# A change to a kernel

A Trainium2 kernel in Tile. Each change is traced through the code before it is run; then its result is given, and at the end why.

## The inputs

From the reference program:

~~~python
D_MODEL = 1024
BATCH = 1
SEQ = 1024
DEPTH = 1
CHUNK = 64
EPS = 1e-6
RWKV_HEAD = 64
RWKV_HEADS = 8
RWKV_WIDTH = RWKV_HEADS * RWKV_HEAD
DECAY_LORA = 64
ICLR_LORA = 64
GATE_LORA = 128
GN_EPS = 64e-5
MLSTM_HEADS = 4
MLSTM_DK = 64
MLSTM_DV = 128
MLSTM_QK = MLSTM_HEADS * MLSTM_DK
MLSTM_WIDTH = MLSTM_HEADS * MLSTM_DV
CONV_WIDTH = 4
GATE_SOFTCAP = 15.0
MIX_WIDTH = RWKV_WIDTH + MLSTM_WIDTH
RWKV_COLS = 3 * RWKV_WIDTH + DECAY_LORA + ICLR_LORA + GATE_LORA
MLSTM_COLS = 2 * MLSTM_QK + 2 * MLSTM_WIDTH + 2 * MLSTM_HEADS
IN_COLS = RWKV_COLS + MLSTM_COLS
N_GROUPS = 4
EXPERTS_PER_GROUP = 8
N_EXPERTS = N_GROUPS * EXPERTS_PER_GROUP
TOP_K = 2
D_EXPERT = 256
kernel_name = 'hybrid_rwkv7_mlstm_hmoe_block'
~~~

The reference program's inputs, by name, type and shape:

~~~text
x: float32 [1, 1024, 1024]
c: float32 [1, 1024]
ada_w: float32 [1, 1024, 6144]
ada_b: float32 [1, 6144]
mix_norm_w: float32 [1, 1024]
w_in: float32 [1, 1024, 3336]
rwkv_mu: float32 [1, 1792]
rwkv_w0: float32 [1, 512]
rwkv_w_up: float32 [1, 64, 512]
rwkv_a0: float32 [1, 512]
rwkv_a_up: float32 [1, 64, 512]
rwkv_g_up: float32 [1, 128, 512]
rwkv_k_k: float32 [1, 512]
rwkv_k_a: float32 [1, 512]
rwkv_r_k: float32 [1, 8, 64]
rwkv_gn_w: float32 [1, 512]
rwkv_gn_b: float32 [1, 512]
mlstm_conv_w: float32 [1, 4, 512]
mlstm_conv_b: float32 [1, 512]
mlstm_i_b: float32 [1, 4]
mlstm_f_b: float32 [1, 4]
mlstm_hn_w: float32 [1, 512]
w_out: float32 [1, 1024, 1024]
ffn_norm_w: float32 [1, 1024]
moe_w_group: float32 [1, 1024, 4]
moe_b_group: float32 [1, 4]
moe_w_router: float32 [1, 1024, 32]
moe_b_router: float32 [1, 32]
moe_w_gate: float32 [1, 32, 1024, 256]
moe_w_up: float32 [1, 32, 1024, 256]
moe_w_down: float32 [1, 32, 256, 1024]
final_norm_w: float32 [1024]
~~~

## The kernel

This version passes the check below. Parts that the changes do not touch are left out, as marked.

~~~python
from contextlib import ExitStack
import math
import concourse.bass as bass
import concourse.tile as tile
from concourse import mybir
from concourse._compat import with_exitstack
from concourse.masks import make_identity
F32 = mybir.dt.float32
F32R = mybir.dt.float32r
BF16 = mybir.dt.bfloat16
I32 = mybir.dt.int32
AF = mybir.ActivationFunctionType
ALU = mybir.AluOpType
AX = mybir.AxisListType
PSUM = bass.MemoryType.PSUM
DRAM = bass.MemoryType.DRAM
P = 128
D = 1024
S = 1024
KD = D // P
NT = S // P
T = 64
NC = S // T
SH = 512
CU = SH // T
# ... lines 26 to 29 left out
def f32(n):
    return max(4 * n, 256) / 2400.0
def f1(n):
    return n / 2400.0
LAT = dict(split=3.56, split2=1.5, fetch=4.0, job=1.5, prep0=2.5, prep1=3.06, prep2=11.15, v=0.11, lev1=1.06, lev2=0.35, lev3=1.09, lev4=0.9,
           s1=0.63, s2=0.85, s3=0.51, post1=12.11, post2=5.87, vcm=2.41, gates=20.0, d1=5.0, d2=2.14, d3=0.8, d4=13.0, solve=34.0,
# ... lines 36 to 40 left out
class Block:
    def __init__(self, ctx, tc, aps):
# ... lines 43 to 45 left out
        self.const = ctx.enter_context(tc.tile_pool(name="const", bufs=1))
        self.dram = ctx.enter_context(tc.tile_pool(name="dscr", bufs=1, space=DRAM))
        self.img = {}
        self.psum = ctx.enter_context(tc.tile_pool(name="psum", bufs=1, space=PSUM))
    def tp(self, shape=(P, 512)):
        return self.psum.tile(list(shape), F32, tag="tp", name="tp", bufs=3)
    def lane(self, j):
        return self.psum.tile([P, 512], F32, tag=f"lane{j}", name="lane", bufs=1)
# ... lines 54 to 56 left out
    def identity(self):
        self.ident = self.const.tile([P, P], F32, name="ident")
        make_identity(self.nc, self.ident)
    def constants(self):
# ... lines 61 to 63 left out
        with self.tc.tile_pool(name="ctmp", bufs=1, side="right") as tmp:
# ... lines 65 to 126 left out
    def silu_c(self, tmp):
        nc = self.nc
        pt = self.tp()
        nc.tensor.transpose(pt[:, :KD], self.crow, self.ident[:KD, :KD])
        ch = tmp.tile([P, 2, KD], F32, name="chalf")
        nc.vector.tensor_scalar(ch[:, 0], pt[:, :KD], 0.5, None, op0=ALU.mult)
        nc.scalar.activation(ch[:, 1], ch[:, 0], AF.Tanh)
        self.csil = self.const.tile([P, KD], F32, name="csil")
        nc.vector.scalar_tensor_tensor(self.csil, ch[:, 1], 1.0, ch[:, 0], op0=ALU.add, op1=ALU.mult)
    def columns(self, tmp):
# ... lines 137 to 139 left out
        pt = self.tp()
        nc.tensor.transpose(pt[:, :n], rows, self.ident[:n, :n])
# ... lines 142 to 160 left out
    def rsqrt(self, eng, pool, x, tag, bufs=2):
# ... lines 162 to 169 left out
    def ada_first(self, pool):
# ... lines 171 to 185 left out
        for q in range(4):
            with self.tc.high_priority(offset=20000):
                acc = pool.tile([P, 2, n], F32, tag="adq", name="ada_acc", bufs=3)
                for k in range(KD):
                    w = ws[8 * q + k]
                    cs = self.csil[:, k:k + 1]
                    if k < KV:
                        t = pool.tile([P, 2, n], F32, tag="adp", name="ada_p", bufs=3)
                        nc.scalar.activation(t, w, AF.Copy, scale=cs)
# ... lines 195 to 219 left out
    def ada_rest(self, pool):
# ... lines 221 to 240 left out
        pt = self.tp()
        nc.tensor.transpose(pt[0:32, 0:P], self.modc.rearrange("p q k -> p (q k)"), self.ident)
# ... lines 243 to 262 left out
    def h_first(self, hpool, pool, xs):
# ... lines 264 to 268 left out
        with self.tc.high_priority(offset=40000):
            nc.vector.tensor_scalar(s[:, 1], s[:, 0], 1.0 / D, 1e-6, op0=ALU.mult, op1=ALU.add)
            self.rsqrt(nc.vector, pool, s[:, 1], "xrs4", 1)
            for i, t in enumerate(xs):
                if i % 2:
                    nc.scalar.activation(t, t, AF.Copy, scale=s[:, 1, i:i + 1])
# ... lines 275 to 277 left out
        for k in range(KD):
            pt = self.tp()
            for j in range(4):
                nc.tensor.transpose(pt[:, j * P:(j + 1) * P], xs[j][:, k * P:(k + 1) * P], self.ident)
            nc.scalar.copy(xT[:, k], pt)
        self.h_tiles(hpool)
        def close(k):
            hi, lo = self.hT
            sc, bi = self.avm[:, k:k + 1], self.shm[:, k:k + 1]
            nc.scalar.activation(hi[:, k], xT[:, k], AF.Identity, bias=bi, scale=sc)
# ... lines 288 to 290 left out
    def h_second(self, hpool, pool):
# ... lines 292 to 302 left out
        for k in range(KD):
            pt = self.tp()
            for j in range(4):
                nc.tensor.transpose(pt[:, j * P:(j + 1) * P], xs[j][:, k * P:(k + 1) * P], self.ident)
            sc, bi = self.avm[:, k:k + 1], self.shm[:, k:k + 1]
            v = pool.tile([P, SH], F32, tag="hv", name="hv", bufs=1)
            nc.scalar.activation(hi[:, k], pt, AF.Identity, bias=bi, scale=sc)
# ... lines 310 to 313 left out
    def y_split(self, k, t, cs=slice(0, SH)):
        hi, lo = (x[:, k, cs] for x in self.hT)
        self.nc.scalar.copy(hi, t)
# ... lines 317 to 380 left out
    def split_w(self, raw, q, pool=None):
# ... lines 382 to 386 left out
        nc.scalar.copy(hi, raw)
        (nc.gpsimd if q else nc.vector).tensor_tensor(lo, raw, hi.bitcast(F32), op=ALU.subtract)
        return hi, lo
    def shift_out(self, ps, mu_i, out, h):
# ... lines 391 to 394 left out
        nc.scalar.activation(out, ps, AF.Copy, scale=omu)
# ... lines 396 to 417 left out
    def lora_gd(self, pool, h, ps):
        gd = pool.tile([P, SH], F32, tag="gd", name="gd", bufs=2)
        self.shift_out(ps, 13, gd, h)
        self.nc.scalar.activation(gd, gd, AF.Tanh, scale=0.5)
# ... lines 422 to 436 left out
    def add(self, gen, last=False):
# ... lines 438 to 481 left out
        job.at = b.weave.now + LAT['fetch']
# ... lines 483 to 531 left out
EL, OL = slice(0, T), slice(T, P)
# ... lines 533 to 543 left out
    def tile(self, name, shape, bufs=1, tag=None):
        return self.b.sp.tile([P] + list(shape), F32, tag=tag or name, name=name, bufs=bufs)
def ch(t):
# ... lines 547 to 594 left out
def unit_prep(u):
# ... lines 596 to 600 left out
    nc.scalar.activation(sq, k, AF.Square, scale=col['rwkv_k_k'][:, p:p + 1])
    yield 0, LAT['prep0']
    sw = tile("sw", [SH], bufs=1)
    aa = tile("aa", [SH], bufs=1)
    ps = self.tp()
    nc.tensor.matmul(ps, self.wa[EL, p * P:(p + 1) * P], wd[EL], start=True, stop=True)
    nc.scalar.activation(sw, ps, AF.Tanh, bias=half['rwkv_w0'][:, p:p + 1], scale=0.5)
    nc.vector.tensor_scalar(sw, sw, 0.5, 0.5, op0=ALU.mult, op1=ALU.add)
    ps = self.tp()
    nc.tensor.matmul(ps, self.wa[OL, p * P:(p + 1) * P], wd[OL], start=True, stop=True)
    nc.scalar.activation(aa, ps, AF.Tanh, bias=half['rwkv_a0'][:, p:p + 1], scale=0.5)
    pn = self.tp()
    for i in range(IU):
        nc.tensor.matmul(pn[:, 2 * i:2 * i + 2], sq[:, i * P:(i + 1) * P], self.headsel, start=True, stop=True)
    nrm = tile("nrm", [2 * IU], bufs=2)
    nc.vector.tensor_scalar(nrm, pn[:, 0:2 * IU], 1e-24, None, op0=ALU.max)
    self.rsqrt(nc.vector, self.sp, nrm, "nrs")
    cs = tile("cs", [SH], bufs=2)
    nc.vector.tensor_tensor_scan(cs, self.cmask, sw, 0.0, op0=ALU.mult, op1=ALU.add)
    Wp = tile("Wp", [CU, T + 1])
    nc.gpsimd.memset(Wp[:, :, 0:1], 1.0)
    Ei = tile("Ei", [SH], tag="sw", bufs=1)
    nc.scalar.activation(Wp[:, :, 1:], ch(cs), AF.Exp, scale=-EXPH)
    nc.scalar.activation(Ei, cs, AF.Exp, scale=EXPH)
    WT = tile("WT", [CU], bufs=2)
    nc.gpsimd.tensor_copy(WT, Wp[:, :, T])
    yield 2 * f32(512) + 0.8, LAT['prep1']
    pt = self.tp()
    for j in range(IU):
        for e, es in ((0, EL), (1, OL)):
            nc.tensor.matmul(pt[es, j * P:(j + 1) * P], nrm[:, 2 * j + e:2 * j + e + 1].to_broadcast([P, T]), self.ident,
                             start=True, stop=True)
    kk = tile("kk", [SH])
    nc.vector.scalar_tensor_tensor(kk, k, half['rwkv_k_k'][:, p:p + 1], pt, op0=ALU.mult, op1=ALU.mult)
    yield f32(512), 0
    yield lambda: u.jobs[1].done
    r = u.r
    AR = tile("AR", [CU, 2, T], bufs=2)
    nc.gpsimd.tensor_tensor(AR[:, :, 1, :], ch(r), Wp[:, :, 1:], op=ALU.mult)
    nc.vector.scalar_tensor_tensor(AR[:, :, 0, :], ch(kk), -2.0, Wp[:, :, 0:T], op0=ALU.mult, op1=ALU.mult)
    BK = tile("BK", [CU, 2, T])
    nc.vector.scalar_tensor_tensor(kk, aa, 1.0, kk, op0=ALU.add, op1=ALU.mult)
    nc.vector.tensor_scalar(aa, aa, half['rwkv_k_a'][:, p:p + 1], col['oka'][:, p:p + 1], op0=ALU.mult, op1=ALU.add)
    nc.vector.tensor_tensor(k, k, aa, op=ALU.mult)
    for e, es in ((0, EL), (1, OL)):
        (nc.gpsimd if e else nc.vector).tensor_tensor(BK[es, :, e, :], ch(kk[es]), ch(Ei[es]), op=ALU.mult)
        nc.vector.tensor_tensor(BK[es, :, 1 - e, :], ch(k[es]), ch(Ei[es]), op=ALU.mult)
    nc.vector.scalar_tensor_tensor(r, r, col['rwkv_r_k'][:, p:p + 1], k, op0=ALU.mult, op1=ALU.mult)
    yield 0, LAT['prep2']
    G = [tile(f"G{e}", [CU, P], bufs=2) for e in range(2)]
    mb = self.mask.rearrange("p a t -> p (a t)").unsqueeze(1).to_broadcast([P, 4, P])
    for c4 in range(CU // 4):
        for e, es in ((0, EL), (1, OL)):
            pt = self.tp()
            for j in range(4):
                c = c4 * 4 + j
                nc.tensor.matmul(pt[:, j * P:(j + 1) * P], BK[es, c].rearrange("p a t -> p (a t)"),
                                 AR[es, c].rearrange("p a t -> p (a t)"), start=True, stop=True)
            nc.vector.tensor_tensor(G[e][:, c4 * 4:c4 * 4 + 4, :], pt.rearrange("p (a t) -> p a t", t=P), mb,
                                    op=ALU.mult)
            yield f32(512), 0
    F = self.dram.tile([T, 2, CU, T], F32, tag="dF", name="dF", bufs=2)
    with self.tc.high_priority(offset=20000):
        for e, es in ((0, EL), (1, OL)):
            nc.sync.dma_start(F[:, e], G[e][es, :, 0:T])
    pn = self.tp()
    for i in range(IU):
        nc.tensor.matmul(pn[:, 2 * i:2 * i + 2], r[:, i * P:(i + 1) * P], self.headsel, start=True, stop=True)
    bon = tile("bon", [IU, 2], bufs=2)
    nc.vector.tensor_copy(bon.rearrange("p i e -> p (i e)"), pn[:, 0:2 * IU])
    yield 0.8, 0
    BKT = tile("BKT", [CU, P], bufs=2)
    for c4 in range(CU // 4):
        pt = self.tp()
        for j in range(4):
            nc.tensor.transpose(pt[:, j * P:(j + 1) * P], BK[:, c4 * 4 + j].rearrange("p a t -> p (a t)"), self.ident)
        nc.scalar.copy(BKT[:, c4 * 4:c4 * 4 + 4, :], pt.rearrange("p (a t) -> p a t", t=P))
        yield f32(512), 0
    u.G, u.AR, u.WT, u.BKT, u.bon, u.F = G, AR, WT, BKT, bon, F
def unit_rest(u):
    self, nc, p, h, tile, col = u.b, u.b.nc, u.p, u.h, u.tile, u.b.col
    G, bon = u.G, u.bon
# ... lines 683 to 688 stand in the diff
        pt = self.tp((P, 4, 2, T))
        for j in range(nw):
            w = w0 + j
            nc.tensor.transpose(pt[:, j].rearrange("p a t -> p (a t)"), v[:, w * T:w * T + P], self.ident)
        ne = min(4, CU - w0)
        if ne > 0:
            nc.scalar.copy(UV[0][T:P, w0:w0 + ne, :], pt[T:P, 0:ne, 0, :])
        j0 = 1 if w0 == 0 else 0
        nc.scalar.copy(UV[1][0:T, w0 + j0 - 1:w0 + nw - 1, :], pt[0:T, j0:nw, 1, :])
        if ne > 0:
            i0 = w0 // 2
# ... lines 700 to 713 stand in the diff
    N16 = tile("N16", [16, 16])
    QP = 8 * CU
    RL = 2 * CU * T
    EC = 2 * CU
    for b in range(4):
        src = bass.AP(tensor=F.tensor, offset=F.offset + 16 * b * (RL + 1), ap=[[T, EC], [RL, 16], [1, 16]])
        nc.sync.dma_start(N16[b * EC:(b + 1) * EC], src)
    XD = tile("XD", [16, 2, 16])
    nc.gpsimd.memset(XD[0:QP, :, 0], 0.0)
    nc.gpsimd.memset(bass.AP(tensor=XD.tensor, offset=XD.offset, ap=[[XD.ap[0][0], QP], [33, 16]]), 1.0)
    tmp = tile("Xt", [16, 16])
    for i in range(14, -1, -1):
        n = 15 - i
        t = tmp[0:QP, 0:n, 0:n]
        nc.vector.tensor_tensor(t, N16[0:QP, i, i + 1:].unsqueeze(1).to_broadcast([QP, n, n]),
                                XD[0:QP, i + 1:, 0, i + 1:].rearrange("p j c -> p c j"), op=ALU.mult)
        nc.vector.tensor_reduce(XD[0:QP, i, 0, i + 1:], t, axis=AX.X, op=ALU.add)
    nc.gpsimd.tensor_copy(XD[0:QP, :, 1], XD[0:QP, :, 0].rearrange("p i j -> p j i"))
    X16 = tile("X16", [CU, 32])
    D16 = tile("D16", [CU, 32])
    RI = EC * 32
    im = self.img[u.no % 2]
    for b in range(4):
        dst = bass.AP(tensor=im.tensor, offset=im.offset + b * 32 * RI + 16 * (b % 2),
                      ap=[[32, EC], [RI, 32], [1, 16]])
        nc.sync.dma_start(dst, XD[b * EC:(b + 1) * EC].rearrange("p i x j -> p (i x) j"))
    for xd, t_ in ((1, D16), (0, X16)):
        nc.sync.dma_start(t_.rearrange("p c j -> p (c j)"),
                          bass.AP(tensor=im.tensor, offset=im.offset + xd * RI,
                                  ap=[[RI // 2, 2], [2 * RI, T], [1, RI // 2]]))
    u.X16, u.D16 = X16, D16
def unit_levels(u):
    self, nc, p, h, tile, col = u.b, u.b.nc, u.p, u.h, u.tile, u.b.col
    G, X16, D16 = u.G, u.X16, u.D16
    gsl = [slice(32 * g, 32 * g + 32) for g in range(4)]
    pt = self.tp((P, CU, 32))
    for c in range(CU):
        for g in range(4):
            bl = g % 2
            nc.tensor.matmul(pt[gsl[g], c, :], G[g // 2][gsl[g], c, bl * 32:bl * 32 + 32], D16[gsl[g], c, :],
                             start=True, stop=True, tile_position=(32 * g, 32 * g))
    X = tile("X", [CU, T], bufs=2)
    nc.gpsimd.memset(X, 0.0)
    T1 = tile("T1", [CU, 32])
    nc.vector.tensor_tensor(T1, pt, self.ll16.unsqueeze(1).to_broadcast([P, CU, 32]), op=ALU.mult)
    yield 1.0, LAT['lev1']
    pd = self.tp((P, CU, 32))
    for c in range(CU):
        for g in range(4):
            nc.tensor.matmul(pd[gsl[g], c, :], X16[gsl[g], c, :], T1[gsl[g], c, :], start=True, stop=True,
                             tile_position=(32 * g, 32 * g))
    D32 = tile("D32", [CU, 32])
    nc.vector.tensor_tensor(D32, pd, D16, op=ALU.add)
    for g in range(4):
        bl = g % 2
        nc.vector.transpose(X[gsl[g], :, 32 * bl:32 * bl + 32], D32[gsl[g]])
    yield 1.05, LAT['lev2']
    pt = self.tp((P, CU, 32))
    for c in range(CU):
        for e in range(2):
            o = e * T
            nc.tensor.matmul(pt[o + 32:o + 64, c, :], G[e][o:o + 32, c, 32:64], D32[o:o + 32, c, :],
                             start=True, stop=True, tile_position=(o, o + 32))
    T2 = tile("T2", [CU, 32], tag="T1")
    for e in range(2):
        o = e * T
        nc.scalar.copy(T2[o + 32:o + 64], pt[o + 32:o + 64])
    yield 0.4, LAT['lev3']
    pt = self.tp((P, CU, 32))
    for c in range(CU):
        for e in range(2):
            o = e * T
            nc.tensor.matmul(pt[o:o + 32, c, :], T2[o + 32:o + 64, c, :], X[o + 32:o + 64, c, 32:64],
                             start=True, stop=True, tile_position=(o + 32, o))
    for e in range(2):
        o = e * T
        nc.scalar.copy(X[o:o + 32, :, 32:64], pt[o:o + 32])
    yield 0.7, LAT['lev4']
    u.X = X
    gn = u.gn = tile("gn", [2, P], bufs=2)
    nc.sync.dma_start(gn[:, 0], bcast_rows(self.a['rwkv_gn_w'][:, p * P:(p + 1) * P], P))
# ... lines 795 to 801 stand in the diff
    else:
        st = self.state[p]
    Y = tile("Y", [IU, 2, T], bufs=2)
    py = self.psum.tile([P, 2, 8, T], F32, tag="y", name="py", bufs=1)
    for c in range(CU):
        o = (c % 2) * T
# ... lines 808 to 828 stand in the diff
            nc.tensor.matmul(pp[EL], BKT[:, c, 0:T], UV[0][:, c, :], start=True, stop=True)
            nc.tensor.matmul(pp[OL], BKT[:, c, T:P], UV[1][:, c, :], start=True, stop=True)
            sn = tile("st", [T], bufs=3) if c < CU - 1 else tile(f"stf{p}", [T])
            nc.vector.scalar_tensor_tensor(sn, pp, WT[:, c:c + 1], sW, op0=ALU.mult, op1=ALU.add)
        for e, es in ((0, EL), (1, OL)):
            nc.tensor.matmul(py[o:o + T, e, i, :], G[e][:, c, T:P], UV[e][:, c, :], start=False, stop=True)
        if not (h == 1 and c == CU - 1):
            st = sn
        yield 0.44, LAT['s3']
    if h == 0:
        self.state[p] = st
    yv = py[:, :, 0:IU, :]
    sm = tile("gsm", [2, IU])
    nc.vector.tensor_reduce(sm, yv, axis=AX.X, op=ALU.add)
    nc.vector.tensor_scalar(sm, sm, -1.0 / T, None, op0=ALU.mult)
    nc.vector.tensor_tensor(Y.rearrange("p i e v -> p e i v"), yv, sm.unsqueeze(3).to_broadcast([P, 2, IU, T]), op=ALU.add)
    u.Y = Y
def unit_post(u):
    self, nc, p, h, tile, col = u.b, u.b.nc, u.p, u.h, u.tile, u.b.col
    Y, bv = u.Y, u.bv
    bs = slice(h * SH, h * SH + SH)
    gd = self.gd[h]
    G2 = 2 * IU
    Yf = Y.rearrange("p i e v -> p (i e) v")
    y2 = tile("y2", [G2, T])
    nc.scalar.activation(y2, Yf, AF.Square)
    vr = tile("gvr", [G2])
    nc.vector.tensor_reduce(vr, y2, axis=AX.X, op=ALU.add)
    nc.vector.tensor_scalar(vr, vr, 1.0 / T, 64e-5, op0=ALU.mult, op1=ALU.add)
    self.rsqrt(nc.vector, self.sp, vr, "nrs")
    nc.vector.tensor_tensor(Yf, Yf, vr.unsqueeze(2).to_broadcast([P, G2, T]), op=ALU.mult)
    Yw = Y.rearrange("p i e v -> p i (e v)")
    gn = u.gn
    gw = gn[:, 0].unsqueeze(1).to_broadcast([P, IU, P])
    gb = gn[:, 1].unsqueeze(1).to_broadcast([P, IU, P])
    bvw = bv.rearrange("p i e v -> p i (e v)")
    nc.gpsimd.tensor_tensor(bvw, bvw, gb, op=ALU.add)
    nc.vector.tensor_tensor(Yw, Yw, gw, op=ALU.mult)
    nc.vector.tensor_tensor(Yw, Yw, bvw, op=ALU.add)
    yield 0, LAT['post1']
    pg = self.tp()
    for j in range(IU):
        nc.tensor.matmul(pg[:, j * P:(j + 1) * P], gd[:, j * P:(j + 1) * P], self.gu[:, p * P:(p + 1) * P],
                         start=True, stop=True)
    nc.vector.tensor_tensor(Yw, Yw, pg.rearrange("p (a t) -> p a t", t=P), op=ALU.mult)
    yield f32(512), LAT['post2']
    pt = self.tp()
    for j in range(IU):
        nc.tensor.transpose(pt[:, j * P:(j + 1) * P], Yw[:, j, :], self.ident)
    yt = tile("yt", [SH], tag="y2")
    nc.scalar.copy(yt, pt)
    if u.no < 7:
        nc.sync.dma_start(self.yTd[p * P:(p + 1) * P, bs], yt)
    else:
        self.y_late = yt
    yield f32(512), 0
QCOL, VCOL, OCOL, GCOL = 1792, 2304, 2816, 3328
QOP = 1024
def mlstm_jobs(self, pool, h):
    nc = self.nc
    hs = slice(h * SH, (h + 1) * SH)
    def qk(j):
        def f(ps):
            cw, cb = self.half['mlstm_conv_w'], self.half['mlstm_conv_b']
            u3 = self.u3[:, j]
            o = pool.tile([P, SH], F32, tag="qko", name="qko", bufs=2)
            tap = lambda i: cw[:, i * 4 + j:i * 4 + j + 1]
            nc.scalar.activation(o, ps, AF.Identity, bias=cb[:, j:j + 1], scale=tap(3))
            for s in (1, 2, 3):
                nc.vector.scalar_tensor_tensor(o[:, s:], ps[:, 0:SH - s], tap(3 - s), o[:, s:],
                                               op0=ALU.mult, op1=ALU.add)
            if h == 0:
                nc.vector.tensor_copy(u3, ps[:, SH - 3:])
            else:
                for s in (1, 2, 3):
                    nc.vector.scalar_tensor_tensor(o[:, 0:s], u3[:, 3 - s:3], tap(3 - s), o[:, 0:s],
                                                   op0=ALU.mult, op1=ALU.add)
            sg = pool.tile([P, SH], F32, tag="qks", name="qks", bufs=1)
            nc.scalar.activation(sg, o, AF.Tanh)
            nc.vector.scalar_tensor_tensor(o, sg, 1.0, o, op0=ALU.add, op1=ALU.mult)
            nc.sync.dma_start(self.qod[j * P:(j + 1) * P, hs], o)
        return f
    def v(j):
        def f(ps):
            o = pool.tile([P, SH], F32, tag="qko", name="vcm", bufs=2)
            nc.scalar.copy(o, ps)
            yield 0, LAT['vcm']
            pt = self.tp()
            for i in range(4):
                nc.tensor.transpose(pt[:, i * P:(i + 1) * P], o[:, i * P:(i + 1) * P], self.ident)
            t = pool.tile([P, 4, P], F32, tag="qks", name="vtm", bufs=1)
            nc.scalar.copy(t, pt.rearrange("p (a d) -> p a d", d=P))
# ... lines 921 to 923 left out
    def o_(j):
        def f(ps):
            o = pool.tile([P, SH], F32, tag="qko", name="osg", bufs=2)
            hn = self.half['mlstm_hn_w'][:, j:j + 1]
            nc.scalar.activation(o, ps, AF.Tanh, scale=0.5)
# ... lines 929 to 952 left out
def mlstm_gates(self, pool, h):
    nc = self.nc
    gt = pool.tile([36, SH], F32, name="gt")
    def out(ps):
        nc.scalar.activation(gt, ps[0:36], AF.Tanh, bias=self.gb, scale=1.0 / 15.0)
# ... lines 958 to 964 left out
    nc.scalar.activation(u, gt[F], AF.Exp, scale=-15.0)
# ... lines 966 to 997 left out
    nc.scalar.activation(m, m, AF.Exp, scale=-1.0)
# ... lines 999 to 1002 left out
    pt = self.tp((P, 3, IU, 4))
    for q, src in enumerate((g, wk, m)):
        for i in range(IU):
            nc.tensor.transpose(pt[:, q, i, :], src[:, i, :], self.ident[0:4, 0:4])
# ... lines 1007 to 1011 left out
def mlstm_chunk(self, i, pool):
# ... lines 1013 to 1037 left out
    for e, es in ((0, EL), (1, OL)):
        ps = self.tp((P, 2, P))
        for a in range(2):
            nc.tensor.matmul(ps[:, a, :], k[es, a], q[es, a], start=True, stop=True)
# ... lines 1042 to 1045 left out
    for a in range(2):
        nc.tensor.transpose(ps[:, a].rearrange("p e t -> p (e t)"), k[:, a], self.ident)
# ... lines 1048 to 1055 left out
    for e, es in ((0, EL), (1, OL)):
        num = self.tp((P, 2, 129))
        for a in range(2):
            h = 2 * a + e
            nc.tensor.matmul(num[:, a, :], E[:, h, :], vt[:, h, :], start=True, stop=False)
            nc.tensor.matmul(num[:, a, :], qh[es, a], C[es, a, :], start=False, stop=True)
        y = pool.tile([P, 2, 129], F32, tag=f"mnv{e}", name="mnv", bufs=1)
        nc.scalar.copy(y, num)
        nv.append(y)
        yield 4 * f32(129), 0
    if i < NT - 1:
        pc = self.tp((P, 2, 129))
        for e, es in ((0, EL), (1, OL)):
            for a in range(2):
                nc.tensor.matmul(pc[es, a, :], kw[:, a, e, :], vt[:, 2 * a + e, :], start=True, stop=True)
        Cn = self.const.tile([P, 2, 129], F32, tag="mC", name="mC", bufs=2)
        for a in range(2):
            nc.vector.scalar_tensor_tensor(Cn[:, a], C[:, a], wiB[:, a, P - 1:P], pc[:, a], op0=ALU.mult, op1=ALU.add)
# ... lines 1074 to 1092 left out
    pt = self.tp((P, 4, P))
    for e in range(2):
        y = nv[e]
        for a in range(2):
            h = 2 * a + e
            nc.tensor.transpose(pt[:, h, :], y[:, a, 0:128], self.ident)
    yT = pool.tile([P, 4, P], F32, tag="myT", name="myT", bufs=1)
    nc.vector.tensor_tensor(yT, pt, og, op=ALU.mult)
# ... lines 1101 to 1107 left out
SL = 112
# ... lines 1109 to 1128 left out
def router_x(self, pool):
# ... lines 1130 to 1148 left out
    while xs:
        h, j, t = xs.pop(0)
        pt = self.tp()
        for i in range(4):
            nc.tensor.transpose(pt[:, i * P:(i + 1) * P], t[:, i, :], self.ident)
        xT = pool.tile([P, SH], F32, tag="lxt", name="lxt", bufs=2)
        nc.scalar.copy(xT, pt)
# ... lines 1156 to 1158 left out
def out_jobs(self, pool, h):
    nc = self.nc
    ahead = []
    def out(j):
        js = slice(j * P, (j + 1) * P)
        def f(ps):
# ... lines 1165 to 1181 left out
            for i in range(4):
                nc.tensor.transpose(pt[:, i * P:(i + 1) * P], o[:, i * P:(i + 1) * P], self.ident)
            xs = pool.tile([P, 4, P], F32, tag="qko" if h else "qks", name="x2", bufs=2 if h else 1)
            nc.scalar.copy(xs, pt.rearrange("p (i d) -> p i d", d=P))
# ... lines 1186 to 1206 left out
def out_setup(self, pool):
    nc = self.nc
    sel = pool.tile([4, 3, P], F32R, name="sel")
    for q in range(3):
        nc.vector.tensor_copy(sel[:, q], self.ident[0:4, q + 1:q + 2].to_broadcast([4, P]))
# ... lines 1212 to 1215 left out
    nc.scalar.copy(hi, raw)
    nc.vector.tensor_tensor(lo, raw, hi.bitcast(F32), op=ALU.subtract)
    yield 0, LAT['rows']
    for q, t in ((0, self.shf), (2, self.gf)):
        for b in range(2):
# ... lines 1221 to 1224 left out
            nc.scalar.copy(t[:, bs], pt)
# ... lines 1226 to 1230 left out
def route_setup(self, pool):
# ... lines 1232 to 1248 left out
    nc.vector.tensor_tensor(self.tris, self.tri, self.ident, op=ALU.subtract)
# ... lines 1250 to 1264 left out
def first_max(self, pool, v, n, tag):
# ... lines 1266 to 1269 left out
    nc.vector.tensor_reduce(m[:, 0], v, axis=AX.X, op=ALU.max)
    nc.vector.tensor_tensor(o, v, mb(0), op=ALU.is_equal)
    nc.vector.tensor_tensor(o, o, self.desc[:, 0:n].unsqueeze(1).to_broadcast([P, 4, n]), op=ALU.mult)
    nc.vector.tensor_reduce(m[:, 1], o, axis=AX.X, op=ALU.max)
    nc.vector.tensor_tensor(o, o, mb(1), op=ALU.is_equal)
    return m[:, 0], o
def route(self, h, pool):
# ... lines 1277 to 1280 left out
    nc.vector.tensor_reduce(rs, self.ss[:, h], axis=AX.X, op=ALU.add)
    nc.scalar.activation(rs, rs, AF.Sqrt, bias=self.eps[:, 0:1], scale=1.0 / D)
# ... lines 1283 to 1294 left out
    nc.vector.tensor_reduce(sel, t, axis=AX.X, op=ALU.add)
# ... lines 1296 to 1311 left out
    pr = self.psum.tile([P, 4, 32], F32, tag="ch", name="prk", bufs=1)
    for i in range(4):
        n = 4 * h + i
        for j in range(n):
            nc.tensor.matmul(pr[:, i], self.onesb, self.M[:, j], start=(j == 0), stop=False)
        nc.tensor.matmul(pr[:, i], self.tris, self.M[:, n], start=(n == 0), stop=True)
# ... lines 1318 to 1322 left out
    tt(rk.rearrange("p (i k) e -> p i k e", k=2), O2, pr.unsqueeze(2).to_broadcast([P, 4, 2, 32]), op=ALU.mult)
    nc.vector.tensor_reduce(rank, rk, axis=AX.X, op=ALU.add)
    R = pool.tile([P, 8, P], F32R, tag="rR", name="rR", bufs=1)[:, :, 0:SL]
    for q in range(0, 8, 4):
        tt(R[:, q:q + 4], self.slot.unsqueeze(1).to_broadcast([P, 4, SL]), rank[:, q:q + 4].unsqueeze(2).to_broadcast([P, 4, SL]), op=ALU.is_equal)
    yield 0.05 * (16 * h + 10), LAT['e4']
    pt = self.tp()
    for q in range(8):
        nc.tensor.matmul(pt[0:SL, 0:32], R[:, q, :], OT.rearrange("p i k e -> p (i k) e")[:, q], start=(q == 0), stop=(q == 7))
# ... lines 1332 to 1335 left out
    nc.vector.tensor_reduce(c(0), ex, axis=AX.X, op=ALU.add)
# ... lines 1337 to 1346 left out
    def weights():
        pt = self.tp((P, 2, 32))[0:SL]
        for q in range(8):
            nc.tensor.matmul(pt, R[:, q, :].bitcast(F32), OW[:, q], start=(q == 0), stop=(q == 7))
# ... lines 1351 to 1360 left out
    nc.vector.tensor_reduce(pf, rk, axis=AX.X, op=ALU.add)
# ... lines 1362 to 1365 left out
def moe_counts(self):
    nc, c = self.nc, self.const
    pr = self.psum.tile([P, 32], F32, tag="ch", name="pcnt", bufs=1)
    for j in range(NT):
        nc.tensor.matmul(pr, self.onesb, self.M[:, j, :], start=(j == 0), stop=(j == NT - 1))
    self.cnt = c.tile([P, 32], F32, name="cnt")
    nc.vector.tensor_copy(self.cnt, pr)
# ... lines 1373 to 1390 left out
def moe_split(self, e, qs, engs=None):
# ... lines 1392 to 1394 left out
    for n, q in enumerate(qs):
        src = (a, b)[q // 2][:, 2 * (q % 2):2 * (q % 2) + 2].rearrange("p k f -> p (k f)")
        h, l = (self.ms.tile([P, D], F32R, tag="w" + v, name="w" + v, bufs=HB) for v in "hl")
        nc.scalar.copy(h, src)
# ... lines 1399 to 1408 left out
def moe_turn(self, t, n):
    pt = self.tp((P, n, P))[:, :, 0:SL]
    for j in range(n):
        self.nc.tensor.transpose(pt[:, j, :], t[:, j * P:(j + 1) * P], self.ident[0:SL, 0:SL])
    return pt
def moe_turn_x(self, xt, h):
    pt = self.tp((P, 4, P))[:, :, 0:SL]
    v = xt[:, h * 512:h * 512 + 512].rearrange("s (k p w) -> s k w p", w=2, p=P)
    for j in range(4):
        self.nc.tensor.transpose(pt[:, j, :], v[:, j // 2, j % 2], self.ident[0:SL, 0:SL])
    return pt
def pair(self, pool, tag, n, bufs=1):
    return tuple(pool.tile([P, n, P], F32R, tag=tag + v, name=tag + v, bufs=bufs)[:, :, 0:SL] for v in "hl")
def high(self, hl, src, bs=slice(None)):
    self.nc.scalar.copy(hl[0][:, bs], src)
# ... lines 1424 to 1438 left out
def moe_act(self, pool, act):
    a = pool.tile([P, 2, SL], F32, tag="a", name="a", bufs=2)
    self.nc.scalar.copy(a, moe_turn(self, act, 2))
    return a
def moe_down(self, a, e):
    d = self.slots[e % len(self.slots)][2]
    y = self.psum.tile([P, 2, 512], F32, tag="y", name="yd", bufs=1)[0:SL]
# ... lines 1446 to 1449 left out
def moe_y(self, pool, py, cw, ys=None):
# ... lines 1451 to 1457 left out
def moe_ysplit(self, ys, n, eng):
    nc = self.nc
    h, l = (self.ms.tile([P, D], F32R, tag="w" + v, name="w" + v, bufs=HB)[0:SL] for v in "hl")
    for b in range(D // n):
        bs = slice(b * n, b * n + n)
        nc.scalar.copy(h[:, bs], ys[:, bs])
# ... lines 1464 to 1468 left out
def moe_start(self):
# ... lines 1470 to 1472 left out
    for j in range(3):
        t = self.ms.tile([P, D], F32, name=f"xt{j}")[0:SL]
        nc.scalar.copy(t, self.rrow[0:SL, 0, 0, 3:4].to_broadcast([SL, D]))
# ... lines 1476 to 1535 left out
    py = self.moe_down(a, 31)
# ... lines 1537 to 1564 left out
def final_sum(self, yl, k, j, ps=None):
    i, b = k // 2, k % 2
    if ps is None:
        q = k % 6
        ps = self.tp() if q < 3 else self.lane(q - 4) if q > 3 else self.psum.tile([P, 512], F32, tag="ch", name="fs", bufs=1)
# ... lines 1570 to 1586 left out
def final_scale(self, i):
# ... lines 1588 to 1590 left out
    nc.scalar.activation(s[:, 1:2], s[:, 0:1], AF.Sqrt, bias=self.eps[:, 0:1], scale=1.0 / D)
def final_out(self, i):
# ... lines 1593 to 1597 left out
    else:
        nc.scalar.activation(x, x, AF.Copy, scale=s)
        nc.gpsimd.tensor_tensor(x, x, self.fw, op=ALU.mult)
    nc.sync.dma_start(self.a['out'].rearrange("b s d -> (b s) d")[i * P:(i + 1) * P, :], x)
def overflow(self, pool, last):
# ... lines 1603 to 1607 left out
    one = pool.tile([P, 32], F32, name="ov1")
    nc.vector.memset(one, 1.0)
    inc = pool.tile([P, 32], F32, name="inc")
    nc.vector.tensor_tensor_scan(inc, one, nov, 0.0, op0=ALU.mult, op1=ALU.add)
# ... lines 1612 to 1630 left out
    with tc.For_i(0, nt, 1):
# ... lines 1632 to 1644 left out
        nc.vector.tensor_reduce(c(0), m, axis=AX.X, op=ALU.add)
        nc.vector.tensor_tensor(m, m, nov, op=ALU.mult)
        nc.vector.tensor_reduce(c(1), m, axis=AX.X, op=ALU.add)
# ... lines 1648 to 1652 left out
        nc.vector.tensor_reduce(c(4), m, axis=AX.X, op=ALU.add)
# ... lines 1654 to 1692 left out
def build(ctx, tc, aps):
# ... lines 1694 to 1705 left out
    with tc.tile_pool(name="st", bufs=1, reuse_waits="tile") as st:
        b.identity()
        b.columns_load(st, True)
        b.columns_load(st, False)
        xs = [b.load_x(st, i, 4) for i in range(4)]
        ada = b.ada_first(st)
        parts = []
        for q in range(4):
            next(ada)
            for j in range(EN[q], EN[q + 1]):
                pool = (st, None)[j < 2]
                parts.append([b.split_w(r, i, pool) for i, r in enumerate(b.fetch_w(b.a['w_in'], EARLY[j], P, pool))])
        b.silu_c(st)
        b.constants()
        b.h_first(hp, st, xs)
        b.columns(st)
        py = b.psum.tile([P, 2, 512], F32, tag="y", name="pe", bufs=1)
# ... lines 1723 to 1737 left out
    if True:
# ... lines 1739 to 1761 left out
        def misc():
            b.images(sp)
            with tc.tile_pool(name="g0", bufs=1, **right) as pool:
                yield 'gates'
                yield from mlstm_gates(b, pool, 0)
            with tc.tile_pool(name="ad", bufs=1, **right) as pool:
                yield 'ada'
                yield from b.ada_rest(pool)
            with tc.tile_pool(name="lx", bufs=1, **right) as pool:
                yield 'rx'
                yield from router_x(b, pool)
            with tc.tile_pool(name="h1", bufs=1, **right) as pool:
                yield 'h'
                yield from b.h_second(hp, pool)
            with tc.tile_pool(name="at0", bufs=1, **right) as pool:
# ... lines 1777 to 1781 left out
            with tc.tile_pool(name="g1", bufs=1, **right) as pool:
# ... lines 1783 to 1785 left out
            with tc.tile_pool(name="at1", bufs=1, **right) as pool:
# ... lines 1787 to 1808 left out
        def routes():
# ... lines 1810 to 1818 left out
            with tc.tile_pool(name="ob", bufs=1, reuse_waits="tile") as ob:
# ... lines 1820 to 1846 left out
        with left:
            with tc.tile_pool(name="me", bufs=1, reuse_waits="tile") as me:
# ... lines 1849 to 1879 left out
~~~

## The check

Each version is built for the chip and then run in the instruction-level simulator with its race detector on. The run must end, and the outputs must be finite and agree with the reference within bounds. A version can fail by a data race, a semaphore race, a deadlock, NaN or inf, wrong values, a read of memory that it has not written, or a refusal by the build. The simulator fills memory that was never written with NaN and refuses most reads of bytes that still belong to an earlier tile. Tile gives a tile its slot at its first write; tiles of one tag take their slots in the order in which the code first writes them, while other ready work may be reordered; a deadlock over slots is found when the kernel is built.

## Change 1, to the kernel above

~~~diff
--- before.py
+++ after.py
@@ -683,6 +683,8 @@
     yield lambda: u.jobs[2].done
     v = u.v
     UV = [tile(f"UV{e}", [CU, T], bufs=2) for e in range(2)]
+    nc.gpsimd.memset(UV[0][EL], 0.0)
+    nc.gpsimd.memset(UV[1][OL], 0.0)
     bv = tile("bv", [IU, 2, T], bufs=2)
     for w0 in range(0, CU + 1, 4):
         nw = min(4, CU + 1 - w0)
@@ -700,14 +702,7 @@
             nc.vector.tensor_tensor(bv[:, i0:i0 + 2], pt[:, 1:4:2],
                                     bon[:, i0:i0 + 2].unsqueeze(3).to_broadcast([P, 2, 2, T]), op=ALU.mult)
         yield nw * f32(P), LAT['v']
-    AV = tile("AV", [CU, T], bufs=2)
-    pt = self.tp((P, CU, T))
-    for c in range(CU):
-        nc.tensor.matmul(pt[EL, c, :], G[0][OL, c, 0:T], UV[0][OL, c, :], start=True, stop=True)
-        nc.tensor.matmul(pt[OL, c, :], G[1][EL, c, 0:T], UV[1][EL, c, :], start=True, stop=True)
-    nc.scalar.copy(AV, pt)
-    yield 16 * f32(64), 0
-    u.UV, u.bv, u.AV = UV, bv, AV
+    u.UV, u.bv = UV, bv
 def unit_solve(u):
     self, nc, p, h, tile, col = u.b, u.b.nc, u.p, u.h, u.tile, u.b.col
     F = u.F
@@ -795,7 +790,7 @@
     nc.sync.dma_start(gn[:, 1], bcast_rows(self.a['rwkv_gn_b'][:, p * P:(p + 1) * P], P))
 def unit_scan(u):
     self, nc, p, h, tile, col = u.b, u.b.nc, u.p, u.h, u.tile, u.b.col
-    G, AR, WT, BKT, UV, AV, X = u.G, u.AR, u.WT, u.BKT, u.UV, u.AV, u.X
+    G, AR, WT, BKT, UV, X = u.G, u.AR, u.WT, u.BKT, u.UV, u.X
     if h == 0:
         st = tile("st", [T], bufs=3)
         nc.gpsimd.memset(st, 0.0)
@@ -808,21 +803,23 @@
         i = c // 2
         last = h == 1 and c == CU - 1
         pc = self.psum.tile([P, T], F32, tag="ch", name="pr", bufs=1)
-        nc.tensor.matmul(pc[EL], AR[EL, c, 0, :], st[EL], start=True, stop=True)
-        nc.tensor.matmul(pc[OL], AR[OL, c, 0, :], st[OL], start=True, stop=True)
+        nc.tensor.matmul(pc[EL], G[0][:, c, 0:T], UV[0][:, c, :], start=True, stop=False)
+        nc.tensor.matmul(pc[OL], G[1][:, c, 0:T], UV[1][:, c, :], start=True, stop=False)
+        nc.tensor.matmul(pc[EL], AR[EL, c, 0, :], st[EL], start=False, stop=True)
+        nc.tensor.matmul(pc[OL], AR[OL, c, 0, :], st[OL], start=False, stop=True)
         R = tile("R", [T], bufs=2)
-        nc.vector.tensor_tensor(R, pc, AV[:, c, :], op=ALU.add)
+        nc.scalar.copy(R, pc)
         for e, es in ((0, EL), (1, OL)):
             nc.tensor.matmul(py[o:o + T, e, i, :], AR[es, c, 1, :], st[es], start=True, stop=False)
         if not last:
             sW = tile("sW", [T], bufs=2)
             nc.gpsimd.tensor_scalar(sW, st, WT[:, c:c + 1], None, op0=ALU.mult)
-        yield 0.44, LAT['s1']
+        yield 0.7, LAT['s1']
         pu = self.psum.tile([P, T], F32, tag="ch", name="pu", bufs=1)
         nc.tensor.matmul(pu[EL], X[EL, c, :], R[EL], start=True, stop=True)
         nc.tensor.matmul(pu[OL], X[OL, c, :], R[OL], start=True, stop=True)
-        nc.vector.tensor_copy(UV[0][EL, c, :], pu[EL])
-        nc.vector.tensor_copy(UV[1][OL, c, :], pu[OL])
+        nc.scalar.copy(UV[0][EL, c, :], pu[EL])
+        nc.scalar.copy(UV[1][OL, c, :], pu[OL])
         yield 0.22, LAT['s2']
         if not last:
             pp = self.psum.tile([P, T], F32, tag="ch", name="pp", bufs=1)
~~~

### Trace

1. The diff, in order.
- `unit_rest`: two Pool memsets are added, on `UV[0][EL]` and `UV[1][OL]` (tags UV0/UV1, bufs=2, [P, 8, 64] F32).
- `unit_rest`: tile `AV` (bufs=2), its one-bank `tp` tile, 16 matmuls, one ScalarE copy and one yield are removed; `u.AV` goes.
- `unit_scan`: `AV` leaves the unpacking.
- `unit_scan`, first stage: `pc` (tag `ch`, one bank) now gets two K=128 matmuls with start=True, then the two K=64 `AR` matmuls with start=False. `R` is a ScalarE copy instead of a VectorE add. A yield figure changes.
- `unit_scan`, second stage: the two copies `pu` -> `UV` move from VectorE to ScalarE.

2. Which rows hold what? `BK[es, :, e, :]` takes `kk*Ei` and `BK[es, :, 1 - e, :]` takes `k*Ei`. The G matmul uses `BK[es, c]` flattened "(a t)" as the stationary operand, so G[0] has b rows on partitions 0..63 and k rows on 64..127, while G[1] has k rows on 0..63 and b rows on 64..127. Columns 0:T come from `AR[..., 0, :]`. The removed code contracted `G[0][OL]` with `UV[0][OL]` and `G[1][EL]` with `UV[1][EL]`: the k rows with v. The new matmuls contract all 128 rows, so they add b rows times the u half of `UV`. The question is whether that half is zero at chunk c.

3. Trips of the loop.
- c=0: `UV[0][0:64, 0, :]` holds the memset zeros. The extra term is 0 times G, and `UV[0][64:128, 0]` holds v. `pc[EL]` = k-part + `AR`·st, which equals the old sum. Afterwards u overwrites `UV[0][EL, 0, :]`.
- c=4: only slices 0..3 of the u half have been overwritten; slice 4 is still zero.
- c=7: slice 7 is still zero when `pc` is formed, then gets u before the `py` matmul.

For e=1 the zero half is `OL`, which is exactly where `nc.scalar.copy(UV[1][OL, c, :], pu[OL])` later writes. The halves match.

4. Are all v bytes of `UV` written? For `UV[0][T:P]`, w0=0 writes 0..3 and w0=4 writes 4..7; at w0=8 ne=0. For `UV[1][0:T]`, w0=0 with j0=1 writes 0..2, w0=4 writes 3..6, and w0=8 with nw=1 writes 7. With the memsets, all 128 partitions of all 8 chunks are defined before the scan reads them.

5. Could 0 × G give NaN? Every element of G is written by the masked `tensor_tensor` from a `pt` filled by four 128-column matmuls, c4 = 0 and 1 covering chunks 0..7. The b-row, 0:T quarter now joined in is the part sent to `F` and solved, and `unit_levels` reads blocks of it as well. A non-finite value in those blocks would already reach the output. Nothing uninitialised enters.

6. Can u be written before `pc` has read the zero? The u copy reads `pu`, `pu` reads `R`, `R` reads `pc` after all four matmuls. The data chain itself orders the overwrite; Tile also records the WAR on `UV`. Moving the copies to ScalarE changes only the engine, and Tile generates the wait.

7. PSUM bits. The sequence in one bank is start on partitions 0..63, start on 64..127, then accumulate on 0..63, then on 64..127. Does the second start clear the first group's bits? The Trainium skill's PSUM page gives `first_mm` a zero region of the whole 2 KiB bank but only the 32-partition quadrants written. `pc[EL]` is quadrants 0 and 1, `pc[OL]` quadrants 2 and 3. The first group's bits survive, so `AR` adds to them. Both accumulate matmuls cover the same 64 columns and partitions as their starts. The open groups are independent.

8. A PE–PE bank conflict? Shapes: G[0] uses rows 0..127, columns 0..63; G[1] rows 0..127, columns 64..127; `AR[EL]` rows 0..63, columns 0..63; `AR[OL]` rows 64..127, columns 64..127. The collision stated by the skill is between different row tiles into the same bank × quadrant. `AR[EL]` and `AR[OL]` are different row tiles but land in different quadrants. G[1] and `AR[OL]` share quadrants 2 and 3, yet the K=128 tile contains the rows 64..127 which `AR[OL]` needs, so they are not disjoint row tiles running side by side; G[0] and `AR[EL]` share rows 0..63 likewise. The skill's tensor engine page has matmuls start and complete in program order. Same-bank order among them holds.

9. Operand legality. Stationary `G[0][:, c, 0:T]` is [128, 64], moving `UV[0][:, c, :]` is [128, 64], output [64, 64] at partition 0 or 64: consistent. Both operands are F32. The Pool memsets touch SBUF only, starting at partitions 0 and 64. ScalarE reads PSUM at fp32 and writes SBUF. `R` is written on all 128 partitions, since `pc` is.

10. Slots. The first write of `UV[0]` and `UV[1]` is now the memset rather than the ScalarE copy. Both sit after `yield lambda: u.jobs[2].done` and before the next yield, so the traced position barely moves. The slot comes from unit n-2, whose last reader is its `py` matmul, as before. One `tp` request per unit is gone. Neighbours on Pool need nothing from this unit's `UV`.

11. Tag `ch`, bufs=1: per chunk the order is `pr`, `pu`, `pp`. `pr` of c+1 can now start without `st`, but it needs `pp` of c released, which happens at the `sn` instruction. That instruction needs `pp`, `WT` and `sW`, none of which needs `pr` of c+1. `sn` is also the `st` that `AR` waits for. No cycle. In h=1, c=7, `pp` is skipped and the next `ch` tile follows `pu`, released by the two ScalarE copies.

12. Removed waits: the `AV` copy once waited on v in `UV` and on G. Now the `pc` matmuls read both directly and get those dependencies. `G` was already alive until the `py` matmuls of the scan, so its lifetime does not grow. `AV` has no remaining printed reader; the weave's lines are left out. Pool `sp` shrinks by 2 × 2 KiB per partition.

13. Numbers: k·v and A·st are now summed in PSUM fp32 instead of a VectorE fp32 add; only rounding differs. The yield figures alter the emission order, not values.

14. Weighing: no step gave a fault. The riskiest access is the start=False `AR` matmul on `pc[EL]` after the start on `pc[OL]` in one bank. It is closed by the quadrant-wise zero region and the `EL`/`OL` slices at 0..63 and 64..127. Next is the full-height read of `UV`, closed by the two added memsets. What remains is the unseen weave and a stricter rule on open groups. The forecast is that the version passes.

Verdict before the run: it passes the check (chance of passing: 88 in 100).

### Result

The version passed the check.

## Why change 1 passed

A near version failed with a data race:

~~~text
PsumBankConflict: PSUM bank conflict (core 0): PE WRITE(cc_1473) and the earlier PE WRITE(cc_1473) both use PSUM bank 7, partitions 0-31, and nothing orders them: the earlier instruction is PE instruction #530 and engine PE is only synchronized with PE instructions through #501. PSUM collision: two Tensor Engine matmuls from different row tiles (stationary operands at SBUF partitions 64 and 0, tiling mode 64x64) write the same PSUM bank quadrant (partitions 0-63 and 0-63) without ordering. The PE array runs different row tiles of one tiling mode concurrently; on trn2 this is NRT error 1004 (PSUM_COLLISION) at 4 or more fp32 columns per matmul and silently wrong sums at 1-2 columns.
[cut]
~~~

From that version to this one (the hunks that bear on the fault; 2 others are left out):

~~~diff
--- before.py
+++ after.py
@@ -684,4 +684,6 @@
     v = u.v
     UV = [tile(f"UV{e}", [CU, T], bufs=2) for e in range(2)]
+    nc.gpsimd.memset(UV[0][EL], 0.0)
+    nc.gpsimd.memset(UV[1][OL], 0.0)
     bv = tile("bv", [IU, 2, T], bufs=2)
     for w0 in range(0, CU + 1, 4):
@@ -797,12 +799,11 @@
     Y = tile("Y", [IU, 2, T], bufs=2)
     py = self.psum.tile([P, 2, 8, T], F32, tag="y", name="py", bufs=1)
-    cc = self.psum.tile([P, 3, T], F32, tag="ch", name="cc", bufs=1)
     for c in range(CU):
         o = (c % 2) * T
         i = c // 2
         last = h == 1 and c == CU - 1
-        pc, pu, pp = (cc[:, j] for j in range(3))
-        nc.tensor.matmul(pc[EL], G[0][OL, c, 0:T], UV[0][OL, c, :], start=True, stop=False)
-        nc.tensor.matmul(pc[OL], G[1][EL, c, 0:T], UV[1][EL, c, :], start=True, stop=False)
+        pc = self.psum.tile([P, T], F32, tag="ch", name="pr", bufs=1)
+        nc.tensor.matmul(pc[EL], G[0][:, c, 0:T], UV[0][:, c, :], start=True, stop=False)
+        nc.tensor.matmul(pc[OL], G[1][:, c, 0:T], UV[1][:, c, :], start=True, stop=False)
         nc.tensor.matmul(pc[EL], AR[EL, c, 0, :], st[EL], start=False, stop=True)
         nc.tensor.matmul(pc[OL], AR[OL, c, 0, :], st[OL], start=False, stop=True)
~~~

The riskiest place is `pc`, where two products are summed in one PSUM bank. The `UV` product is `nc.tensor.matmul(pc[EL], G[0][:, c, 0:T], UV[0][:, c, :], start=True, stop=False)`: 128 rows starting at partition 0. `AR[EL]` then adds with 64 rows.

In the near version the first was `G[0][OL, c, 0:T]`, stationary at partition 64, followed by `AR[EL, c, 0, :]` at partition 0, both into `pc[EL]`. The message reports operands at 64 and 0, mode 64x64, partitions 0-63. It names the tile `cc` but not the two matmuls. Among the printed matmuls into that tile, `G[0][OL...]` is the only one from partition 64 into 0-63. The partner at partition 0 may be `AR[EL]`, or `X[EL]` into `pu`, which shared the `cc` bank.

The rule comes from the message and agrees with the PSUM page of the Trainium skill: different row tiles of one tiling mode must not write one bank quadrant unordered. A K=128 matmul uses all rows, so it is not a 64-row tile of that mode.

The extra rows hold b terms. `nc.gpsimd.memset(UV[0][EL], 0.0)` and its `UV[1][OL]` twin make them add zero until u is written, after `R` has consumed `pc`. The old kernel used the same crossed row halves for `AV`, but each output half there had one row tile.

The trace in hindsight. The forecast was right. Step 8 decided it, by finding that the K=128 tile contains the rows `AR` uses; steps 2 to 4 and 6 show the added half is zero and fully written. In step 8 the closing appeal to program order would not suffice alone: the near version's matmuls were also issued in order and were refused. Step 14 ranked the start flags as the riskiest point, while the near run points to row tiles. Step 12 left readers of `AV` in unprinted lines open; the pass settles that for the build. The pass also settles the doubt on open groups for the checker; on a chip it is not run.

To carry over. When products from different row slices are accumulated into one PSUM region, compare each stationary operand's start partition and height with every other writer of that bank quadrant. If slices are widened to full height instead, check that the added rows are written and zero at that moment.
